# A change to a kernel

A Trainium2 kernel in raw Bass. Each change is traced through the code before it is run; then its result is given, and at the end why.

## The inputs

From the reference program:

~~~python
D_MODEL = 1024
BATCH = 1
SEQ = 1024
DEPTH = 1
DEC_BATCH = 1
DEC_SEQ = 32
PAST_LEN = 256
CHUNK = 64
N_HEADS_A = 16
N_KV_A = 2
HEAD_DIM_A = 64
GROUP_A = N_HEADS_A // N_KV_A
WINDOW = 128
WINDOW_CHUNKS = WINDOW // CHUNK
KV_WIN = min(WINDOW, PAST_LEN)
N_HEADS_B = 4
DQK_B = 128
DV_B = 256
D_FF = 2816
CONV_W = 3
LN_EPS = 1e-5
ALPHA = (2 * DEPTH) ** 0.25
BETA = (8 * DEPTH) ** -0.25
Q_A = N_HEADS_A * HEAD_DIM_A
KV_A_W = N_KV_A * HEAD_DIM_A
QK_B = N_HEADS_B * DQK_B
V_B = N_HEADS_B * DV_B
Z_PARTS = (Q_A, KV_A_W, KV_A_W, QK_B, QK_B, V_B, N_HEADS_B, N_HEADS_B, V_B, D_MODEL, D_MODEL)
Z_WIDTH = int(sum(Z_PARTS))
Z_OFFSETS = tuple(int(v) for v in np.cumsum(Z_PARTS)[:-1])
kernel_name = 'streaming_swa_mlstm_convffn_hybrid_step'
~~~

The reference program's inputs, by name, type and shape:

~~~text
x_prompt: float32 [1, 1024, 1024]
x_sample: float32 [1, 32, 1024]
cache_attn_k: float32 [1, 1, 128, 2, 64]
cache_attn_v: float32 [1, 1, 128, 2, 64]
state_mlstm_C: float32 [1, 1, 4, 256, 128]
state_mlstm_n: float32 [1, 1, 4, 128]
state_mlstm_m: float32 [1, 1, 4]
state_ffn_conv: float32 [1, 1, 2, 5632]
c_prompt: float32 [1, 1024]
c_sample: float32 [1, 1024]
w_ada: float32 [1, 1024, 6144]
b_ada: float32 [1, 6144]
w_in: float32 [1, 1024, 6408]
b_igate: float32 [1, 4]
b_fgate: float32 [1, 4]
attn_sinks: float32 [1, 16]
mlstm_norm_w: float32 [1, 1024]
w_proj_a: float32 [1, 1024, 1024]
w_proj_b: float32 [1, 1024, 1024]
w_out: float32 [1, 1024, 1024]
ln1_w: float32 [1, 1024]
ln1_b: float32 [1, 1024]
w_up: float32 [1, 1024, 5632]
b_up: float32 [1, 5632]
conv_w: float32 [1, 3, 5632]
conv_b: float32 [1, 5632]
w_down: float32 [1, 2816, 1024]
ln2_w: float32 [1, 1024]
ln2_b: float32 [1, 1024]
~~~

## The kernel

This version passes the check below. Parts that the changes do not touch are left out, as marked.

~~~python
from contextlib import ExitStack
import numpy as np
import concourse.bass as bass
from concourse import mybir
F32 = mybir.dt.float32
F32R = mybir.dt.float32r
ALU = mybir.AluOpType
ACT = mybir.ActivationFunctionType
AX = mybir.AxisListType
P = 128
D = 1024
KT = D // P
TP, TS = 1024, 32
T = TP + TS
NT = 3
NW = T // NT
CH = 64
NCH = TP // CH
BAND = 3 * CH
WIN = 128
HB, DV = 4, 256
LC = 128
NLC = TP // LC
UT = 5632 // P
FG = UT // 4
UW = T + 4
CW = UW - 2
ALPHA = 2.0 ** 0.25
EPS = 1e-5
KB_SCALE = 128.0 ** -0.5
# ... lines 31 to 37 stand in the diff
N_PANEL = P_FFN + 6 * FG
M_LN1 = P_FFN
M_FFN = M_LN1 + 1
# ... lines 41 to 49 stand in the diff
    eng.wait_ge(sem, v)
def build(nc, io):
    ctx = ExitStack()
    with ctx:
# ... lines 54 to 69 left out
        def after(name, shape, dt=F32):
            return at(name, shape, (place["end"] + 31) // 32 * 32, dt)
        raw = at("w_raw", [P, 2, D], o_raw)
        whl = at("w_hilo", [P, 2, 2, D], o_whl, F32R)
        XA = at("x_hilo_a", [P, 2, KT, T], o_A, F32R)
        XB = at("x_hilo_b", [P, 2, KT, T], o_B, F32R)
        XC = at("x_c", [P, KT, T], o_C)
        ST = at("stage", [P, 4, UW], o_S)
        small = at("small", [P, N_SMALL], o_M)
        ident = after("ident", [P, P])
        ones = after("ones", [P, P])
        mod = after("mod", [P, 6, KT, 2])
        der = after("der", [P, 6, KT])
# ... lines 83 to 87 left out
        kk = at("k_dup", [P, 2, TP + WIN + TS], o_B)
        vv = after("v_feat", [P, TP + WIN + TS])
# ... lines 90 to 136 left out
        fa = at("ffn_act", [P, 2, 2, 2, T], o_B, F32R)
        ub = after("u_rows", [P, 4, UW])
        fc = after("ffn_consts", [P, FG, 4, 8])
# ... lines 140 to 145 stand in the diff
        def sem(name):
            return ctx.enter_context(nc.semaphore(name))
        raw_in = [sem("raw_in0"), sem("raw_in1")]
        raw_used, split_begun, w_hi, w_ready, w_start = sem("raw_used"), sem("split_begun"), sem("w_hi"), sem("w_ready"), sem("w_start")
        acc_ready = [sem(f"acc_ready{n}") for n in range(NT)]
        acc_free = [sem(f"acc_free{n}") for n in range(NT)]
        c_in, x_in = sem("c_in"), [sem(f"x_in{i}") for i in range(2)]
        ada_in = [sem(f"ada_in{i}") for i in range(KT)]
        adaT_in = [sem(f"adaT_in{i}") for i in range(4)]
        cb_in, ada_used, ada_ev, ada_row, ada_col, adaT_used = (sem(n) for n in ("cb_in", "ada_used", "ada_ev", "ada_row", "ada_col", "adaT_used"))
        sl_e, sl_d = sem("sl_e"), sem("sl_d")
        h_tmp, h_hi, h_lo = sem("h_tmp"), sem("h_hi"), sem("h_lo")
        qkv_ev, kv_in, kv_out = sem("qkv_ev"), sem("kv_in"), sem("kv_out")
        st_rdy, s_rdy, s_used, mx_rdy, ex_rdy, pn_rdy = (sem(n) for n in ("st_rdy", "s_rdy", "s_used", "mx_rdy", "ex_rdy", "pn_rdy"))
        tr_rdy, pt_rdy, pv_rdy, o_used, v_tok = (sem(n) for n in ("tr_rdy", "pt_rdy", "pv_rdy", "o_used", "v_tok_rdy"))
        sp_cp = sem("sp_cp")
        sp_out = [sem("sp_out0"), sem("sp_out1")]
        ml_in, g_in, row_d, row_a, row_p, row_v = (sem(n) for n in ("ml_in", "g_in", "row_d", "row_a", "row_p", "row_v"))
        zc_in = [sem("zc_in0"), sem("zc_in1")]
        sr_rdy, kvt_rdy, d_rdy, wg_rdy, kv_rdy, p_rdy, nu_rdy, e_done, var_rdy, sd_rdy, hn_rdy, ht_rdy, ht_cp = (
            sem(n) for n in ("sr_rdy", "kvt_rdy", "d_rdy", "wg_rdy", "kv_rdy", "p_rdy", "nu_rdy", "e_done", "var_rdy", "sd_rdy",
                             "hn_rdy", "ht_rdy", "ht_cp"))
        hs_out, st_out = sem("hs_out"), sem("st_out")
        ya_hi, ya_lo = sem("ya_hi"), sem("ya_lo")
        og_in, hn_in, sg_rdy, yb_rdy, yb_hi, yb_lo = (sem(n) for n in ("og_in", "hn_in", "sg_rdy", "yb_rdy", "yb_hi", "yb_lo"))
# ... lines 171 to 178 stand in the diff
        def hslot(q):
            return ST[:, (q % 12) // 3, (q % 3) * NW:(q % 3 + 1) * NW]
        adaT_tmp = at("adaT_tmp", [P, 2, D], o_S + 8192)[:, :, :]
        def pieces(n):
            a, b = n * NW, (n + 1) * NW
            return [(a, b, 0)] if b <= TP else [(a, TP, 0), (TP, b, 1)]
        @block.sync
        def _(sp):
            for i in range(2):
                for m in range(KT):
                    wait(sp, ada_used, (i - 1) * KT + m + 1)
                    sp.dma_start(ada[:, m, :], io["w_ada"][i * KT + m]).then_inc(ada_in[m], 16)
            def panel_pair(i):
                for s in range(2):
                    wait(sp, raw_used, 2 * i + s - 1)
                    sp.dma_start(raw[:, s, :], io["w_panels"][bass.ds(i * 2 + s, 1), :, :].rearrange("o p n -> p (o n)"))\
                      .then_inc(raw_in[s], 16)
            panel_pair(0)
            with sp.Fori(1, N_PANEL // 2) as i:
# ... lines 198 to 207 stand in the diff
                    pool.wait_ge(w_hi, i * 2 + s + 1)
                    nc.gpsimd.tensor_tensor(whl[:, s, 1, :], raw[:, s, :], whl[:, s, 0, :].bitcast(F32), ALU.subtract)\
                      .then_inc(w_ready, 1)
# ... lines 211 to 218 stand in the diff
            def gemm_half(p, slot, n, half, rhs):
                if n == 0 and half == 0:
                    pe.wait_ge(w_ready, p + 1)
                if half == 0:
                    wait(pe, acc_free[n], p)
                for k in range(half * KT // 2, (half + 1) * KT // 2):
                    for j, (wi, xi) in enumerate(((0, 0), (0, 1), (1, 0))):
                        last = mm(acc[:, n, 0:NW], whl[:, slot, wi, k * P:(k + 1) * P], rhs[:, xi, k, n * NW:(n + 1) * NW],
                                  start=(k == 0 and j == 0), stop=(k == KT - 1 and j == 2))
                        if n == 0 and k == 0 and j == 0:
                            last.then_inc(w_start, 1)
                if half == 1:
                    last.then_inc(acc_ready[n], 1)
            def gemm(p, slot, n, rhs):
                for half in range(2):
                    gemm_half(p, slot, n, half, rhs)
# ... lines 235 to 259 left out
            def att_scores(c, a, par, g, w, kb):
                if g == 0:
                    pe.wait_ge(st_rdy, c + 1)
                wait(pe, s_used, a)
                if g == 0:
                    if w > kb:
                        nc.tensor.transpose(px[0:w - kb, 0, 384:512], vs[:, par, 0:w - kb], ident[:, :])
                    nc.tensor.transpose(px[0:kb, 1, 384:512], vs[:, par, w - kb:w], ident[:, :])
                for j in range(4):
                    last = mm(px[:, j // 2, (j % 2) * BAND:(j % 2) * BAND + w], qs[:, par, 4 * g + j, :], ks[:, par, g, 0:w],
                              start=True, stop=True, skip_group_check=True)
                last.then_inc(s_rdy, 1)
            def att_transpose(a, g, w, kb):
                pe.wait_ge(pn_rdy, a + 1)
                wait(pe, pt_rdy, a)
                for j in range(4):
                    if w > kb:
                        nc.tensor.transpose(px[0:w - kb, 2, j * P:(j + 1) * P], pb[:, g, j, 0:w - kb], ident[:, :])
                    last = nc.tensor.transpose(px[0:kb, 3, j * P:(j + 1) * P], pb[:, g, j, w - kb:w], ident[:, :])
                last.then_inc(tr_rdy, 1)
            def att_values(a, par, g, w, kb):
                pe.wait_ge(pt_rdy, a + 1)
                wait(pe, o_used, a)
                for e in range(2):
                    out = px[64 * e:64 * e + 64, 4, 0:4 * CH]
                    if w > kb:
                        mm(out, vt[0:w - kb, par, 0, g * 64:g * 64 + 64], pta[0:w - kb, :, 64 * e:64 * e + 64],
                           start=True, stop=False)
                    last = mm(out, vt[0:kb, par, 1, g * 64:g * 64 + 64], ptb[0:kb, :, 64 * e:64 * e + 64],
                              start=(w == kb), stop=True)
                last.then_inc(pv_rdy, 1)
            def att_chunk(c, par, w, kb, wp, kbp):
# ... lines 292 to 305 stand in the diff
            att_chunk(2, 0, BAND, CH, 2 * CH, CH)
            att_chunk(3, 1, BAND, CH, BAND, CH)
            with pe.Fori(2, NCH // 2) as i:
                att_chunk(i * 2, 0, BAND, CH, BAND, CH)
                att_chunk(i * 2 + 1, 1, BAND, CH, BAND, CH)
# ... lines 311 to 316 stand in the diff
                L = LC if c < NLC else TS
                nc.tensor.transpose(px[0:L, 0, 4 * c:4 * c + 4], rowC[:, c * LC:c * LC + L], ident[0:HB, 0:HB])
                nc.tensor.transpose(px[0:L, 0, 64 + 4 * c:68 + 4 * c], rowM[:, c * LC:c * LC + L], ident[0:HB, 0:HB])
            for h in range(HB):
                last = mm(px[:, 0, 128 + 9 * h:137 + 9 * h], sel[:, h, :], mprow[:, :], start=True, stop=True)
            last.then_inc(row_p, 1)
            def ml_unit(c, r, par, h, L):
# ... lines 324 to 334 stand in the diff
                if isinstance(c, int) and c == 0 and h == 0:
                    pe.wait_ge(row_v, 2)
                wait(pe, p_rdy, u)
                mm(px[0:L, 0, 0:L], z[:, h, 0:L], z[:, 4 + h, 0:L], start=True, stop=True)
                tok = slice(c * LC, c * LC + L) if isinstance(c, int) else bass.ds(c * LC, L)
                mm(px[:, 0, P:P + L], sel[:, h, :], rowR[:, tok], start=True, stop=True).then_inc(sr_rdy, 1)
                wait(pe, kv_rdy, u)
# ... lines 342 to 356 left out
            def ml_turn(c, b, L):
                if b == 0:
                    pe.wait_ge(hn_rdy, c + 1)
                wait(pe, ht_cp, c * 2 + b)
                for j in range(4):
                    last = nc.tensor.transpose(px[:, 4, j * P:j * P + L], hn[0:L, 2 * b + j // 2, (j % 2) * P:(j % 2) * P + P],
                                               ident[0:L, 0:L])
                last.then_inc(ht_rdy, 1)
            for c in range(2):
                for h in range(HB):
                    ml_unit(c, 0, c, h, LC)
            with pe.Fori(1, NLC // 2) as i:
                for par in range(2):
                    for h in range(HB):
# ... lines 371 to 394 stand in the diff
                for n in range(NT):
                    mm(px[:, n, 0:NW], ones[:, :], ST[:, 0, n * NW:(n + 1) * NW], start=True, stop=True).then_inc(ln_r, 1)
                    pe.wait_ge(acc_free[n], M)
                    mm(acc[:, n, 0:NW], ones[:, :], ST[:, 1, n * NW:(n + 1) * NW], start=True, stop=True).then_inc(acc_ready[n], 1)
            pe.wait_ge(mg_lo, KT)
# ... lines 400 to 408 stand in the diff
                for n in range(NT):
                    if first:
                        pe.wait_ge(h2_lo, KT * (n + 1))
                    pe.wait_ge(acc_free[n], M)
                    for k in range(KT):
                        for j, (wi, xi) in enumerate(((0, 0), (0, 1), (1, 0))):
                            last = mm(acc[:, n, 0:NW], whl[:, i % 2, wi, k * P:(k + 1) * P], XA[:, xi, k, n * NW:(n + 1) * NW],
                                      start=(k == 0 and j == 0), stop=(k == KT - 1 and j == 2))
# ... lines 417 to 423 stand in the diff
                    if m % 4 == 0:
                        pe.wait_ge(w_ready, pi + s + 1)
                    for n in range(NT):
                        pe.wait_ge(acc_free[n], M + m)
                        for k in range(2):
                            col = ((m % 4) * 2 + k) * P
                            for q, (wi, xi) in enumerate(((0, 0), (0, 1), (1, 0))):
                                last = mm(acc[:, n, 0:NW], whl[:, s, wi, col:col + P], fa[:, par, xi, k, n * NW:(n + 1) * NW],
                                          start=(k == 0 and q == 0), stop=(k == 1 and q == 2))
# ... lines 433 to 440 stand in the diff
                for i in range(4):
                    up(j * 6 + (P_FFN - 2 + i), j * 12 + (M_FFN - 8 + i), i)
                down(j * 6 + (P_FFN + 2), j * 12 + (M_FFN - 4), 1 - par, j - 1)
# ... lines 444 to 452 stand in the diff
            A = nc.scalar.activation
            act.dma_start(small[:, :], io["small"]).then_inc(c_in, 16)
            act.dma_start(ident[:, :], io["ident"]).then_inc(c_in, 16)
            act.dma_start(ones[:, :], io["ones"]).then_inc(c_in, 16)
            for i in range(2):
                act.dma_start(XC[:, 4 * i:4 * i + 4, :], io["x"][:, 4 * i:4 * i + 4, :]).then_inc(x_in[i], 16)
# ... lines 459 to 497 left out
            for p in range(KT, P_ATT):
                row = vv[:, :] if p == P_ATT - 1 else kk[:, p - KT, :]
                for n in range(NT):
                    dst = []
                    for a, b, s in pieces(n):
                        o = WIN * s
# ... lines 504 to 515 stand in the diff
                lo = TP if smp else None
                if isinstance(c, int):
                    qsl = slice(c * CH, c * CH + qn)
# ... lines 519 to 523 left out
                wait(act, s_rdy, c * 2 - 2)
# ... lines 525 to 539 left out
            def spill_take(M, n, slot):
                act.wait_ge(acc_ready[n], M + 1)
                A(ST[:, slot, n * NW:(n + 1) * NW], acc[:, n, 0:NW], ACT.Copy).then_inc(acc_free[n], 1)
            def spill_free(slot, rounds):
                wait(act, sp_out[slot], rounds * 16)
            def spill_store(q, slot):
                act.drain().then_inc(sp_cp, 1)
                act.wait_ge(sp_cp, q + 1)
                act.dma_start(io["zs"][bass.ds(q, 1), :, :].rearrange("o p n -> p (o n)"), ST[:, slot, 0:T]).then_inc(sp_out[slot], 16)
            def att_chunk(c, r, par, w, wp, kbp, wn):
                kb = TS if isinstance(c, int) and c == NCH else CH
# ... lines 551 to 558 left out
                att_exp(c * 2 + 1, 1, w)
                spill_take(c + P_ATT, 1, par)
                spill_take(c + P_ATT, 2, par)
# ... lines 562 to 567 stand in the diff
            act.dma_start(rowI, io["zs"][0, 0:HB, :]).then_inc(g_in, 16)
            act.dma_start(rowF, io["zs"][0, HB:2 * HB, :]).then_inc(g_in, 16)
            act.dma_start(rowE[:, :], io["rmask"]).then_inc(g_in, 16)
# ... lines 571 to 574 left out
            A(rowC[:, :], rowC[:, :], ACT.Exp, scale=-1.0).then_inc(row_a, 1)
# ... lines 576 to 588 left out
            act.wait_ge(kv_out, 16 * 8)
            act.dma_start(sel[:, :, :], io["sel"]).then_inc(ml_in, 16)
            act.dma_start(cmask[:, :], io["cmask"]).then_inc(ml_in, 16)
            act.dma_start(cst[:, 1, :, :], io["c_state"]).then_inc(ml_in, 16)
# ... lines 593 to 599 stand in the diff
                A(em_c[0:L, c, :], em_c[0:L, c, :], ACT.Exp, scale=-1.0)
            act.drain().then_inc(row_v, 1)
            def ml_unit(c, r, par, h, L):
                u = c * 4 + h
                smp = isinstance(c, int) and c == NLC
                first = isinstance(c, int) and c == 0
                act.wait_ge(d_rdy, u + 1)
                A(wd[0:L, 0:L], wd[0:L, 0:L], ACT.Exp)
                bias = mp_c[:, h, c:c + 1] if isinstance(c, int) else mp_c[:, h, bass.ds(c, 1)]
                A(gb[:, 0:L], rs[:, 0:L], ACT.Exp, bias=bias).then_inc(wg_rdy, 1)
# ... lines 610 to 612 left out
                wait(act, nu_rdy, u)
                A(va[0:L, 0:DV], px[0:L, 1, P:3 * P], ACT.Copy)
                act.drain()
                A(kw[0:L, :], px[0:L, 1, 0:P], ACT.Copy, scale=wks[0:L, :]).then_inc(kv_rdy, 1)
                if h in (1, 2) and not first:
                    ml_turn(c - 1, h - 1, LC)
                if h == 1 and not smp:
                    wait(act, nu_rdy, c * 4)
                    load_chunk(c + 1, 1 - par, TS if isinstance(c, int) and c == NLC - 1 else LC)
# ... lines 622 to 642 stand in the diff
                    wait(act, hs_out, c * 16)
                A(hT[:, 4 * b:4 * b + 4, 0:L], px[:, 4, :].rearrange("p (j q) -> p j q", j=4)[:, :, 0:L], ACT.Copy).then_inc(ht_cp, 1)
                if b == 1:
                    act.wait_ge(ht_cp, c * 2 + 2)
                    tok = slice(c * LC, c * LC + L) if isinstance(c, int) else bass.ds(c * LC, L)
                    act.dma_start(io["hs"][:, :, tok].rearrange("j p t -> p j t"), hT[:, :, 0:L]).then_inc(hs_out, 16)
# ... lines 649 to 655 left out
                        ml_unit(i * 2 + par, i, par, h, LC)
            for c in range(NLC - 2, NLC):
                for h in range(HB):
# ... lines 659 to 664 stand in the diff
            act.dma_start(io["c_out"].rearrange("s p h v -> p s h v"), cst[:, :, :, :]).then_inc(st_out, 16)
            act.dma_start(io["m_out"][0], rowM[:, TP - 1:TP]).then_inc(st_out, 16)
            act.dma_start(io["m_out"][1], rowM[:, T - 1:T]).then_inc(st_out, 16)
            act.wait_ge(sp_out[0], 16 * ((N_SPILL + 1) // 2))
            act.wait_ge(sp_out[1], 16 * (N_SPILL // 2))
            act.wait_ge(hs_out, 16 * (NLC + 1))
            act.wait_ge(st_out, 48)
            def load_gate(q0, m, s, used):
                wait(act, gt_used, used)
                act.dma_start(ST[:, 2 + s, 0:T], io["zs"][q0 + m]).then_inc(gt_in[s], 16)
# ... lines 675 to 690 left out
            for m in range(KT):
                act.wait_ge(gt_in[m % 2], 16 * (4 + m // 2 + 1))
                A(ST[:, 2 + m % 2, 0:T], ST[:, 2 + m % 2, 0:T], ACT.Sigmoid).then_inc(gt_rdy, 1)
                act.wait_ge(mg_rdy, m + 1)
                A(XA[:, 0, m, :], ST[:, 0, 0:T], ACT.Copy).then_inc(mg_hi, 1)
                if m + 2 < KT:
                    load_gate(Q_GB, m + 2, m % 2, KT + m + 1)
# ... lines 698 to 704 stand in the diff
                wait(act, gt_used, 2 * KT if m < 2 else 0)
                if m >= 2:
                    squares(0, m - 2)
                act.dma_start(ST[:, 2 + m % 2, 0:T], io["x"][:, m, :]).then_inc(xr_in[m % 2], 16)
            squares(0, KT - 2)
            squares(0, KT - 1)
            def ln_sqrt(ln):
                act.wait_ge(ln_v, ln + 1)
                A(lst[:, 2, :], lst[:, 2, :], ACT.Sqrt).then_inc(ln_s, 1)
            ln_sqrt(0)
            act.dma_start(fc[:, :, :, :], io["ffn_consts"]).then_inc(fc_in, 16)
            for n in range(NT):
                for k in range(KT):
                    q = n * KT + k
                    act.wait_ge(ln_t, q + 1)
                    if q >= 12:
                        act.wait_ge(h2_lo, q - 11)
# ... lines 722 to 730 stand in the diff
                wait(act, cv_d, j * 4 + i - 3)
                A(ub[:, i, TP + 2:TP + 4], fca[:, i, 5:7], ACT.Copy)
                for n in range(NT):
                    act.wait_ge(acc_ready[n], M + 1)
                    for a, b, s in pieces(n):
                        last = A(ub[:, i, 2 + a + 2 * s:2 + b + 2 * s], acc[:, n, a - n * NW:b - n * NW], ACT.Identity,
                                 bias=fca[:, i, 0:1])
                    last.then_inc(acc_free[n], 1)
                act.drain().then_inc(u_rdy, 1)
                wait(act, fa_lo, j * 2)
# ... lines 741 to 758 left out
            act.wait_ge(fc_in, 16)
            act.wait_ge(h2_lo, NT * KT)
# ... lines 761 to 764 left out
            act.wait_ge(cs_out, 1)
            act.dma_start(io["cs_out"], cs[:, :, :, :]).then_inc(cs_out, 16)
# ... lines 767 to 777 stand in the diff
        @block.vector
        def _(dve):
# ... lines 780 to 783 left out
            V.tensor_tensor(silu[:, 1, :, :], silu[:, 0, :, :], small[:, C_C:C_C + 16].rearrange("p (k s) -> p k s", s=2),
                            ALU.mult).then_inc(sl_d, 1)
# ... lines 786 to 792 left out
            def h_low(q):
                n, k = divmod(q, KT)
                dve.wait_ge(h_hi, q + 1)
                cols = slice(n * NW, (n + 1) * NW)
# ... lines 797 to 874 left out
            def att_chunk(c, par, w, wp):
                kb = TS if isinstance(c, int) and c == NCH else CH
# ... lines 877 to 928 left out
            def ml_unit(c, par, h, L):
                u = c * 4 + h
                ci = c if isinstance(c, int) else None
                def col(t, n=L):
                    return t[0:n, c, h:h + 1] if ci is not None else \
                        t[0:n, bass.ds(c, 1), h:h + 1].rearrange("p a b -> p (a b)")
                dve.wait_ge(sr_rdy, u + 1)
                V.tensor_copy(rs[:, 0:L], px[:, 0, P:P + L])
                dve.drain()
                V.scalar_tensor_tensor(wd[0:L, 0:L], rs[0:L, 0:L], col(at_c), cmask[0:L, 0:L], ALU.add, ALU.add).then_inc(d_rdy, 1)
                dve.wait_ge(wg_rdy, u + 1)
                V.scalar_tensor_tensor(pt[0:L, 0:L], px[0:L, 0, 0:L], KB_SCALE, wd[0:L, 0:L], ALU.mult, ALU.mult)
                V.tensor_tensor(qg[:, 0:L], zc[:, par, 4 + h, 0:L], gb[:, 0:L], ALU.mult)
                dve.drain().then_inc(p_rdy, 1)
                if h == 0 and ci != 0:
                    ml_norm(c - 1, LC)
                dve.wait_ge(nu_rdy, u + 1)
                s = 1 if ci == NLC else 0
                V.scalar_tensor_tensor(cst[:, s, h, :], cst[:, s, h, :], gb[:, L - 1:L], px[:, 3, 0:DV + 1], ALU.mult, ALU.add)
                V.tensor_scalar(dn[0:L, 0:1], px[0:L, 2, DV:DV + 1], -1.0, col(em_c), ALU.mult, ALU.max)
                dve.drain()
                V.tensor_tensor(dn[0:L, 0:1], dn[0:L, 0:1], px[0:L, 2, DV:DV + 1], ALU.max)
                dve.drain()
                V.reciprocal(dn[0:L, 1:2], dn[0:L, 0:1])
                dve.drain()
                V.tensor_scalar(hh[0:L, h, :], px[0:L, 2, 0:DV], dn[0:L, 1:2], None, ALU.mult)
                dve.drain().then_inc(e_done, 1)
                V.bn_stats(bst[0:L, h, :], hh[0:L, h, :])
                dve.drain()
                V.bn_aggr(mv[0:L, h, :], bst[0:L, h, :])
                if h == HB - 1:
                    dve.drain()
                    V.tensor_scalar(rstd[0:L, :], mv[0:L, :, 1], EPS, None, ALU.add).then_inc(var_rdy, 1)
# ... lines 962 to 973 left out
            with dve.Fori(1, NLC // 2) as i:
                for par in range(2):
                    for h in range(HB):
# ... lines 977 to 985 stand in the diff
                dve.wait_ge(hn_in, 16 * (m + 1))
                dve.wait_ge(sg_rdy, m + 1)
                V.scalar_tensor_tensor(ST[:, 0, 0:T], ST[:, 0, 0:T], small[:, C_NW + m:C_NW + m + 1], ST[:, 1, 0:T],
                                       ALU.mult, ALU.mult).then_inc(yb_rdy, 1)
                dve.wait_ge(yb_hi, m + 1)
                V.tensor_tensor(XB[:, 1, m, :], ST[:, 0, 0:T], XB[:, 0, m, :].bitcast(F32), ALU.subtract).then_inc(yb_lo, 1)
                dve.wait_ge(gt_rdy, m + 1)
                for n in range(NT):
                    dve.wait_ge(acc_ready[n], P_PA + m + 1)
# ... lines 995 to 997 left out
            for m in range(KT):
                dve.wait_ge(gt_rdy, KT + m + 1)
                for n in range(NT):
                    dve.wait_ge(acc_ready[n], P_PB + m + 1)
                    V.tensor_tensor(ST[:, 0, n * NW:(n + 1) * NW], acc[:, n, 0:NW], ST[:, 2 + m % 2, n * NW:(n + 1) * NW], ALU.mult)\
                     .then_inc(acc_free[n], 1)
                dve.drain().then_inc(gt_used, 1)
                V.tensor_tensor(ST[:, 0, 0:T], ST[:, 0, 0:T], XC[:, m, :], ALU.add).then_inc(mg_rdy, 1)
# ... lines 1006 to 1012 stand in the diff
                for n in range(NT):
                    dve.wait_ge(acc_ready[n], P_OUT + m + 1)
                    for a, b, s in pieces(n):
                        last = V.scalar_tensor_tensor(XC[:, m, a:b], acc[:, n, a - n * NW:b - n * NW], mod[:, 2, m, s:s + 1],
                                                      ST[:, 2 + m % 2, a:b], ALU.mult, ALU.add)
# ... lines 1018 to 1024 stand in the diff
                dve.drain()
                V.tensor_tensor(lst[:, 2, :], lst[:, 0, :], lst[:, 0, :], ALU.mult)
                dve.drain()
# ... lines 1028 to 1031 left out
                V.reciprocal(lst[:, 2, :], lst[:, 2, :]).then_inc(ln_v, 1)
                dve.wait_ge(ln_s, ln + 1)
# ... lines 1034 to 1037 left out
                for q in range(2):
                    V.tensor_tensor(ST[:, q, 0:TP].rearrange("p (c l) -> p c l", c=NLC),
                                    ident[:, :].unsqueeze(1).to_broadcast([P, NLC, LC]),
                                    lst[:, 3 + q, 0:NLC].unsqueeze(2).to_broadcast([P, NLC, LC]), ALU.mult)
# ... lines 1042 to 1052 stand in the diff
                if k == 0:
                    dve.wait_ge(ln_r, NT)
                    for b in range(NT):
                        dve.wait_ge(acc_ready[b], M_LN1 + 1)
                V.tensor_tensor(XC[:, k, cols], XC[:, k, cols], px[:, n, 0:NW], ALU.mult)
# ... lines 1058 to 1069 stand in the diff
                return fc[:, j, :, :] if isinstance(j, int) else fc[:, bass.ds(j, 1), :, :].rearrange("p o a b -> p (o a) b")
            def cout(j, i, a):
# ... lines 1072 to 1124 left out
            with dve.Fori(0, (FG - 1) // 2) as i:
                ffn_iter(i * 2 + 1, 1, i * 24 + (M_FFN + 8))
                ffn_iter(i * 2 + 2, 0, i * 24 + (M_FFN + 20))
            dve.drain().then_inc(cs_out, 1)
# ... lines 1129 to 1143 stand in the diff
    "c_state": (P, HB, DV + 1), "ffn_consts": (P, FG, 4, 8),
}
OUT_SHAPES = {
# ... lines 1147 to 1152 left out
def kernel(**inputs):
# ... lines 1154 to 1159 left out
    qa, ka, va, qb, kb, vb, ig, fg, og, ga, gb = np.split(w_in, cut, axis=1)
# ... lines 1161 to 1173 left out
    def cols(v):
# ... lines 1175 to 1214 left out
    io, feed = {}, {}
    for name, shape in IN_SHAPES.items():
        feed[f"in_{name}"] = np.ascontiguousarray(arrays[name].reshape(shape), dtype=f)
        io[name] = nc.dram_tensor(f"in_{name}", shape, F32, kind="ExternalInput").ap()
    for name, shape in OUT_SHAPES.items():
        io[name] = nc.dram_tensor(f"out_{name}", shape, F32, kind="ExternalOutput").ap()
    io["zs"] = nc.dram_tensor("z_spill", (N_SPILL, P, T), F32, kind="Internal").ap()
    io["hs"] = nc.dram_tensor("h_spill", (KT, P, T), F32, kind="Internal").ap()
# ... lines 1223 to 1236 left out
~~~

## The check

Each version is built for the chip and then run in the instruction-level simulator with its race detector on. The run must end, and the outputs must be finite and agree with the reference within bounds. A version can fail by a data race, a semaphore race, a deadlock, NaN or inf, wrong values, a read of memory that it has not written, or a refusal by the build. The simulator fills memory that was never written with NaN and refuses most reads of bytes that still belong to an earlier tile.

## Change 1, to the kernel above

~~~diff
--- before.py
+++ after.py
@@ -31,7 +31,7 @@
 P_ATT = 11
 P_ML = P_ATT + NCH + 1
 PPC = 3
-P_PA = P_ML + PPC * NLC
+P_PA = P_ML + 3 * KT
 P_PB = P_PA + KT
 P_OUT = P_PB + KT
 P_FFN = P_OUT + KT
@@ -41,9 +41,14 @@
 M_LN2 = M_FFN + 12 * FG
 N_SPILL = P_PA - P_ATT
 Q_O, Q_GB, Q_GA = 17, 25, 33
-PART0 = (0, 5, 9, 14, 18)
 C_BADA, C_L1W, C_L1B, C_L2W, C_L2B, C_NW, C_C, C_SINK, C_BI, C_BF, C_M0 = 0, 48, 56, 64, 72, 80, 88, 104, 112, 113, 114
 N_SMALL = 116
+LN2_DVE, LN2_POOL = (0, 1, 3, 4, 5, 7), (2, 6)
+LN2_ORDER = (0, 1, 3, 2, 4, 5, 7, 6)
+def ml_part(c):
+    if isinstance(c, int) and c >= NLC - 2:
+        return PPC * (NLC - 2) + 2 * (c - NLC + 2), (0, 3, 6, 9, 12)
+    return c * PPC, ((6, 9, 12, 15, 18) if isinstance(c, int) and c == 0 else (0, 5, 9, 14, 18))
 def wait(eng, sem, v):
     if isinstance(v, int) and v <= 0:
         return
@@ -140,6 +145,7 @@
         cs = after("conv_out", [P, FG, 4, 4])
         fca = after("consts_act", [P, 4, 8])
         fcd = after("consts_dve", [P, 4, 8])
+        lsum = after("ln_sums", [P, 2, T])
         assert place["end"] <= o_C
         acc = ctx.enter_context(nc.psum_tensor("acc", [P, NT, 512], F32))
         px = ctx.enter_context(nc.psum_tensor("px", [P, 5, 512], F32))
@@ -171,8 +177,8 @@
         gt_in = [sem("gt_in0"), sem("gt_in1")]
         gt_rdy, gt_used, mg_rdy, mg_hi, mg_lo = (sem(n) for n in ("gt_rdy", "gt_used", "mg_rdy", "mg_hi", "mg_lo"))
         xr_in = [sem("xr_in0"), sem("xr_in1")]
-        r_rdy, ln_sq, ln_squ, ln_v, ln_s, ln_dg, ln_r, ln_t = (sem(n) for n in ("r_rdy", "ln_sq", "ln_squ", "ln_v", "ln_s", "ln_dg", "ln_r", "ln_t"))
-        h2_t, h2_hi, h2_lo, fc_in = (sem(n) for n in ("h2_t", "h2_hi", "h2_lo", "fc_in"))
+        ln_s1, s1_add, sq_used, r_rdy, ln_sq, ln_squ, ln_v, ln_s, ln_dg, ln_r, ln_t, ln_bc, ln_p, ln_m = (sem(n) for n in ("ln_s1", "s1_add", "sq_used", "r_rdy", "ln_sq", "ln_squ", "ln_v", "ln_s", "ln_dg", "ln_r", "ln_t", "ln_bc", "ln_p", "ln_m"))
+        h2_hi, h2_lo, fc_in = (sem(n) for n in ("h2_hi", "h2_lo", "fc_in"))
         u_rdy, cv_a, cv_d, gl_rdy, pr_rdy, fa_hi, fa_lo = (sem(n) for n in ("u_rdy", "cv_a", "cv_d", "gl_rdy", "pr_rdy", "fa_hi", "fa_lo"))
         y_rdy, y_out, cs_out = sem("y_rdy"), sem("y_out"), sem("cs_out")
         block = ctx.enter_context(nc.Block())
@@ -198,10 +204,12 @@
                 panel_pair(i)
         @block.gpsimd
         def _(pool):
-            def split_pair(i):
+            def split_pair(i, both=False):
                 for s in range(2):
                     pool.wait_ge(raw_in[s], (i + 1) * 16)
-                    if not isinstance(i, int):
+                    if both:
+                        pool.wait_ge(ln_squ, 1)
+                    elif not isinstance(i, int):
                         pool.wait_ge(w_start, i * 2 + s)
                     pool.sem_inc(split_begun, 1)
                     nc.gpsimd.tensor_copy(whl[:, s, 0, :], raw[:, s, :]).then_inc(w_hi, 1)
@@ -211,8 +219,26 @@
                     pool.wait_ge(w_ready, i * 2 + s + 1)
                     pool.sem_inc(raw_used, 1)
             split_pair(0)
-            with pool.Fori(1, N_PANEL // 2) as i:
+            with pool.Fori(1, P_FFN // 2) as i:
                 split_pair(i)
+            split_pair(P_FFN // 2, both=True)
+            for q in range(NT * KT):
+                n, k = divmod(q, KT)
+                cols = slice(n * NW, (n + 1) * NW)
+                pool.wait_ge(h2_hi, q + 1)
+                nc.gpsimd.tensor_tensor(XA[:, 1, k, cols], hslot(q), XA[:, 0, k, cols].bitcast(F32), ALU.subtract).then_inc(h2_lo, 1)
+            with pool.Fori(P_FFN // 2 + 1, N_PANEL // 2) as i:
+                split_pair(i)
+            for k in range(1, KT - 1):
+                pool.wait_ge(r_rdy, KT + k + 1)
+                wait(pool, s1_add, k - 1)
+                nc.gpsimd.tensor_tensor(lsum[:, 0, :], XC[:, 0, :] if k == 1 else lsum[:, 0, :], XC[:, k, :], ALU.add)\
+                  .then_inc(s1_add if k < KT - 2 else ln_s1, 1)
+            pool.wait_ge(ln_bc, 2)
+            for i, k in enumerate(LN2_POOL):
+                nc.gpsimd.tensor_tensor(XC[:, k, :], XC[:, k, :], lsum[:, 0, :], ALU.mult).then_inc(ln_m, 1)
+                pool.wait_ge(ln_m, i + 1)
+                nc.gpsimd.tensor_tensor(XC[:, k, :], XC[:, k, :], lsum[:, 1, :], ALU.add).then_inc(ln_p, 1)
         @block.tensor
         def _(pe):
             mm = nc.tensor.matmul
@@ -292,14 +318,18 @@
                 slot = (P_ATT + par) % 2
                 first = isinstance(c, int) and c == 0
                 for g in range(2):
+                    if first and g == 0:
+                        for half in range(2):
+                            gemm_half(P_ATT, slot, 0, half, XA)
+                        att_scores(0, 0, 0, 0, w, kb)
+                        gemm_half(P_ATT, slot, 1, 0, XA)
+                        continue
                     before = (c * 2 - 1, 1 - par, 1, wp, kbp) if g == 0 else (c * 2, par, 0, w, kb)
                     att_scores(c, c * 2 + g, par, g, w, kb)
                     gemm_half(c + P_ATT, slot, *divmod(3 * g, 2), XA)
-                    if g or not first:
-                        att_transpose(before[0], before[2], before[3], before[4])
+                    att_transpose(before[0], before[2], before[3], before[4])
                     gemm_half(c + P_ATT, slot, *divmod(3 * g + 1, 2), XA)
-                    if g or not first:
-                        att_values(*before)
+                    att_values(*before)
                     gemm_half(c + P_ATT, slot, *divmod(3 * g + 2, 2), XA)
             att_chunk(0, 0, CH, CH, 0, 0)
             att_chunk(1, 1, 2 * CH, CH, CH, CH)
@@ -311,6 +341,8 @@
             att_chunk(NCH, 0, WIN + TS, TS, BAND, CH)
             att_transpose(2 * NCH + 1, 1, WIN + TS, TS)
             att_values(2 * NCH + 1, 0, 1, WIN + TS, TS)
+            for n in range(NT):
+                gemm(P_ML, P_ML % 2, n, XA)
             pe.wait_ge(row_d, 2)
             pe.wait_ge(ml_in, 16 * 3)
             for c in range(NLC + 1):
@@ -324,11 +356,13 @@
                 u = c * 4 + h
                 z = zc[:, par, :, :]
                 smp = isinstance(c, int) and c == NLC
-                part = [] if smp else list(range(PART0[h], PART0[h + 1]))
+                q0, cuts = ml_part(c)
+                part = list(range(cuts[h], cuts[h + 1]))
                 def share(n):
                     for i in part[:n]:
                         b = i // 6
-                        gemm_half(c * PPC + (P_ML + b), (P_ML + par + b) % 2, *divmod(i % 6, 2), XA)
+                        slot = (P_ML + b + (q0 if isinstance(c, int) else par)) % 2
+                        gemm_half(q0 + (P_ML + b), slot, *divmod(i % 6, 2), XA)
                     del part[:n]
                 if h == 0:
                     pe.wait_ge(zc_in[par], (r + 1) * 16)
@@ -371,24 +405,31 @@
                         ml_unit(i * 2 + par, i, par, h, LC)
             for h in range(HB):
                 ml_unit(NLC, NLC // 2, 0, h, TS)
-            for b in range(2):
-                ml_turn(NLC, b, TS)
-            def panels8(p0, rhs):
-                with pe.Fori(0, KT // 2) as i:
+            def panels8(p0, rhs, first=0):
+                with pe.Fori(first, KT // 2) as i:
                     for s in range(2):
                         for n in range(NT):
                             gemm(i * 2 + (p0 + s), (p0 + s) % 2, n, rhs)
-            pe.wait_ge(ya_lo, KT)
-            panels8(P_PA, XA)
+            for n in range(NT):
+                pe.wait_ge(ya_lo, KT * (n + 1))
+                gemm(P_PA, P_PA % 2, n, XA)
+            for b in range(2):
+                ml_turn(NLC, b, TS)
+            for n in range(NT):
+                gemm(P_PA + 1, (P_PA + 1) % 2, n, XA)
+            panels8(P_PA, XA, 1)
             pe.wait_ge(yb_lo, KT)
             panels8(P_PB, XB)
-            def ln_sum(ln, k):
-                for bank, src, ready in ((3, XC[:, k, :], r_rdy), (4, ST[:, k % 2, 0:T], ln_sq)):
-                    pe.wait_ge(ready, KT * ln + k + 1)
-                    for c in range(NLC + 1):
-                        L = LC if c < NLC else TS
-                        last = mm(px[0:L, bank, c:c + 1], src[:, c * LC:c * LC + L], ones[:, 0:1],
-                                  start=(k == 0 and c == 0), stop=(k == KT - 1), skip_group_check=True)
+            def ln_sum(ln):
+                k = KT - 1
+                for tail, src, ready, counts in ((0, (lsum[:, 0, :], lsum[:, 1, :]), (ln_s1, sq_used), (ln + 1, (KT - 2) * (ln + 1))),
+                                                (1, (XC[:, k, :], ST[:, k % 2, 0:T]), (r_rdy, ln_sq), (KT * (ln + 1), KT * (ln + 1)))):
+                    for q in range(2):
+                        pe.wait_ge(ready[q], counts[q])
+                        for c in range(NLC + 1):
+                            L = LC if c < NLC else TS
+                            last = mm(px[0:L, 3 + q, c:c + 1], src[q][:, c * LC:c * LC + L], ones[:, 0:1],
+                                      start=(tail == 0 and c == 0), stop=(tail == 1), skip_group_check=True)
                 last.then_inc(ln_squ, 1)
             def ln_spread(M, ln):
                 pe.wait_ge(ln_dg, ln + 1)
@@ -400,9 +441,7 @@
             for m in range(KT):
                 for n in range(NT):
                     gemm(P_OUT + m, (P_OUT + m) % 2, n, XA)
-                    if n == 1 and m >= 1:
-                        ln_sum(0, m - 1)
-            ln_sum(0, KT - 1)
+            ln_sum(0)
             ln_spread(M_LN1, 0)
             def up(pi, M, i, first=False):
                 pe.wait_ge(w_ready, pi + 1)
@@ -417,7 +456,7 @@
                             if n == 0 and k == 0 and j == 0:
                                 last.then_inc(w_start, 1)
                     last.then_inc(acc_ready[n], 1)
-            def down(pi, M, par, j, each=None):
+            def down(pi, M, par, j):
                 pe.wait_ge(fa_lo, j * 2 + 2)
                 for m in range(KT):
                     s = m // 4
@@ -433,8 +472,6 @@
                                 if m % 4 == 0 and n == 0 and k == 0 and q == 0:
                                     last.then_inc(w_start, 1)
                         last.then_inc(acc_ready[n], 1)
-                    if each:
-                        each(m)
             for i in range(4):
                 up(P_FFN + i, M_FFN + i, i, first=(i == 0))
             def ffn_iter(j, par):
@@ -444,9 +481,8 @@
             with pe.Fori(0, (FG - 1) // 2) as i:
                 ffn_iter(i * 2 + 1, 1)
                 ffn_iter(i * 2 + 2, 0)
-            down(P_FFN + 6 * FG - 2, M_FFN + 12 * FG - 8, 0, FG - 1, each=lambda m: m >= 2 and ln_sum(1, m - 2))
-            ln_sum(1, KT - 2)
-            ln_sum(1, KT - 1)
+            down(P_FFN + 6 * FG - 2, M_FFN + 12 * FG - 8, 0, FG - 1)
+            ln_sum(1)
             ln_spread(M_LN2, 1)
         @block.scalar
         def _(act):
@@ -504,12 +540,6 @@
                         dst.append((row[:, a + o:b + o], a - n * NW, b - n * NW))
                     take(p, n, dst)
             act.drain().then_inc(qkv_ev, 1)
-            act.wait_ge(qkv_ev, 1)
-            act.wait_ge(kv_in, 48)
-            for j in range(2):
-                for s, a in ((0, TP - WIN), (1, TP + TS)):
-                    act.dma_start(io["k_out"][j, s], kk[0:64, j, a:a + WIN]).then_inc(kv_out, 16)
-                    act.dma_start(io["v_out"][j, s], vv[64 * j:64 * j + 64, a:a + WIN]).then_inc(kv_out, 16)
             def att_stage(c, par, w):
                 smp = isinstance(c, int) and c == NCH
                 qn = TS if smp else CH
@@ -562,6 +592,12 @@
                 spill_store(c, par)
             act.wait_ge(ada_ev, 2)
             att_stage(0, 0, CH)
+            act.wait_ge(qkv_ev, 1)
+            act.wait_ge(kv_in, 48)
+            for j in range(2):
+                for s, a in ((0, TP - WIN), (1, TP + TS)):
+                    act.dma_start(io["k_out"][j, s], kk[0:64, j, a:a + WIN]).then_inc(kv_out, 16)
+                    act.dma_start(io["v_out"][j, s], vv[64 * j:64 * j + 64, a:a + WIN]).then_inc(kv_out, 16)
             att_chunk(0, 0, 0, CH, 0, 0, 2 * CH)
             att_chunk(1, 0, 1, 2 * CH, CH, CH, BAND)
             act.wait_ge(sp_out[0], 16)
@@ -593,7 +629,22 @@
             def load_chunk(c, par, L):
                 tok = slice(c * LC, c * LC + L) if isinstance(c, int) else bass.ds(c * LC, L)
                 act.dma_start(zc[:, par, :, 0:L], io["zs"][1:17, :, tok].rearrange("q p t -> p q t")).then_inc(zc_in[par], 16)
+            def ml_spill(c, r, par, b, n):
+                q0 = ml_part(c)[0]
+                if isinstance(c, int):
+                    slot = (Q_O + q0 + b) % 2
+                    earlier = (Q_O + q0 + b) // 2
+                else:
+                    slot = (Q_O + par + b) % 2
+                    earlier = r * PPC + (Q_O + PPC * par + b) // 2
+                if n == 0:
+                    spill_free(slot, earlier)
+                spill_take(q0 + (P_ML + b), n, slot)
+                if n == NT - 1:
+                    spill_store(q0 + (Q_O + b), slot)
             load_chunk(0, 0, LC)
+            for n in range(NT):
+                ml_spill(0, 0, 0, 0, n)
             act.wait_ge(row_v, 1)
             for c in range(NLC + 1):
                 L = LC if c < NLC else TS
@@ -622,21 +673,10 @@
                 if h == 3:
                     act.wait_ge(var_rdy, c + 1)
                     A(rstd[0:L, :], rstd[0:L, :], ACT.Sqrt).then_inc(sd_rdy, 1)
-                if smp:
-                    act.wait_ge(acc_ready[NT - 1], P_PA)
-                    for k in (2 * h, 2 * h + 1):
-                        A(XA[:, 0, k, :], XC[:, k, :], ACT.Copy).then_inc(ya_hi, 1)
-                    return
-                for i in range(PART0[h], PART0[h + 1]):
-                    if i % 2 == 0:
-                        continue
-                    b, n = i // 6, (i % 6) // 2
-                    slot = (1 + par + b) % 2
-                    if n == 0:
-                        spill_free(slot, r * PPC + (17 + PPC * par + b - slot) // 2)
-                    spill_take(c * PPC + (P_ML + b), n, slot)
-                    if n == 2:
-                        spill_store(c * PPC + (17 + b), slot)
+                q0, cuts = ml_part(c)
+                for i in range(cuts[h], cuts[h + 1]):
+                    if i % 2:
+                        ml_spill(c, r, par, i // 6, (i % 6) // 2)
             def ml_turn(c, b, L):
                 act.wait_ge(ht_rdy, c * 2 + b + 1)
                 if b == 0:
@@ -659,6 +699,10 @@
                     ml_unit(c, NLC // 2 - 1, c % 2, h, LC)
             for h in range(HB):
                 ml_unit(NLC, NLC // 2, 0, h, TS)
+            for n in range(NT):
+                act.wait_ge(acc_ready[n], P_PA)
+                for k in range(KT):
+                    A(XA[:, 0, k, n * NW:(n + 1) * NW], XC[:, k, n * NW:(n + 1) * NW], ACT.Copy).then_inc(ya_hi, 1)
             for b in range(2):
                 ml_turn(NLC, b, TS)
             act.wait_ge(e_done, 4 * NLC + 4)
@@ -698,7 +742,7 @@
             def squares(ln, k):
                 act.wait_ge(r_rdy, KT * ln + k + 1)
                 if k >= 2:
-                    act.wait_ge(ln_squ, KT * ln + k - 1)
+                    act.wait_ge(sq_used, (KT - 2) * ln + max(1, k - 2))
                 A(ST[:, k % 2, 0:T], XC[:, k, :], ACT.Square).then_inc(ln_sq, 1)
             act.wait_ge(mg_lo, KT)
             for m in range(KT):
@@ -722,9 +766,10 @@
                     for a, b, s in pieces(n):
                         last = A(hslot(q)[:, a - n * NW:b - n * NW], XC[:, k, a:b], ACT.Identity, scale=der[:, s, k:k + 1],
                                  bias=der[:, 2 + s, k:k + 1])
-                    last.then_inc(h2_t, 1)
-                    act.wait_ge(h2_t, q + 1)
-                    A(XA[:, 0, k, n * NW:(n + 1) * NW], hslot(q), ACT.Copy).then_inc(h2_hi, 1)
+                    for a, b, s in pieces(n):
+                        last = A(XA[:, 0, k, a:b], XC[:, k, a:b], ACT.Identity, scale=der[:, s, k:k + 1],
+                                 bias=der[:, 2 + s, k:k + 1])
+                    last.then_inc(h2_hi, 1)
             def fgroup(j):
                 return fc[:, j, :, :] if isinstance(j, int) else fc[:, bass.ds(j, 1), :, :].rearrange("p o a b -> p (o a) b")
             def ffn_up(j, M, par, i):
@@ -767,11 +812,18 @@
             for k in range(KT):
                 squares(1, k)
             ln_sqrt(1)
-            for k in range(KT):
-                act.wait_ge(ln_t, NT * KT + k + 1)
+            for n in range(NT):
+                act.wait_ge(acc_ready[n], M_LN2 + 1)
+            last = A(lsum[:, 1, :].rearrange("p (n w) -> p n w", n=NT), acc[:, :, 0:NW], ACT.Copy)
+            last.then_inc(ln_bc, 1)
+            for k in LN2_ORDER:
+                if k in LN2_POOL:
+                    act.wait_ge(ln_p, LN2_POOL.index(k) + 1)
+                else:
+                    act.wait_ge(ln_t, NT * KT + LN2_DVE.index(k) + 1)
                 A(XC[:, k, :], XC[:, k, :], ACT.Identity, scale=small[:, C_L2W + k:C_L2W + k + 1],
                   bias=small[:, C_L2B + k:C_L2B + k + 1]).then_inc(y_rdy, 1)
-                act.wait_ge(y_rdy, k + 1)
+                act.wait_ge(y_rdy, LN2_ORDER.index(k) + 1)
                 act.dma_start(io["y"][:, k, :], XC[:, k, :]).then_inc(y_out, 16)
             act.wait_ge(y_out, 16 * KT)
             act.wait_ge(cs_out, 17)
@@ -977,9 +1029,12 @@
                         ml_unit(i * 2 + par, par, h, LC)
             for h in range(HB):
                 ml_unit(NLC, 0, h, TS)
-                for k in (2 * h, 2 * h + 1):
-                    dve.wait_ge(ya_hi, k + 1)
-                    V.tensor_tensor(XA[:, 1, k, :], XC[:, k, :], XA[:, 0, k, :].bitcast(F32), ALU.subtract).then_inc(ya_lo, 1)
+            for n in range(NT):
+                cols = slice(n * NW, (n + 1) * NW)
+                for k in range(KT):
+                    dve.wait_ge(ya_hi, n * KT + k + 1)
+                    V.tensor_tensor(XA[:, 1, k, cols], XC[:, k, cols], XA[:, 0, k, cols].bitcast(F32), ALU.subtract)\
+                     .then_inc(ya_lo, 1)
             ml_norm(NLC, TS)
             dve.drain()
             for m in range(KT):
@@ -1006,7 +1061,18 @@
                 dve.wait_ge(mg_hi, m + 1)
                 V.tensor_tensor(XA[:, 1, m, :], ST[:, 0, 0:T], XA[:, 0, m, :].bitcast(F32), ALU.subtract).then_inc(mg_lo, 1)
                 dve.drain()
+            def ln_add(k):
+                last = V.tensor_tensor(lsum[:, 0, :], XC[:, 0, :] if k == 1 else lsum[:, 0, :], XC[:, k, :], ALU.add)
+                if k == KT - 2:
+                    last.then_inc(ln_s1, 1)
+            def ln_add_square(ln, k):
+                dve.wait_ge(ln_sq, KT * ln + k + 1)
+                V.tensor_tensor(lsum[:, 1, :], ST[:, 0, 0:T] if k == 1 else lsum[:, 1, :], ST[:, k % 2, 0:T], ALU.add)\
+                 .then_inc(sq_used, 1)
             for m in range(KT):
+                if m >= 2:
+                    ln_add(m - 1)
+                    ln_add_square(0, m - 1)
                 dve.wait_ge(xr_in[m % 2], 16 * (m // 2 + 1))
                 V.tensor_scalar(ST[:, 2 + m % 2, 0:T], ST[:, 2 + m % 2, 0:T], ALPHA, None, ALU.mult)
                 dve.drain()
@@ -1018,7 +1084,7 @@
                     last.then_inc(acc_free[n], 1)
                 dve.drain().then_inc(r_rdy, 1)
             def ln_scales(ln):
-                dve.wait_ge(ln_squ, KT * (ln + 1))
+                dve.wait_ge(ln_squ, ln + 1)
                 for q in range(2):
                     V.tensor_copy(lst[:, q, 0:NLC], px[:, 3 + q, 0:NLC])
                     V.tensor_copy(lst[0:TS, q, NLC:NLC + 1], px[0:TS, 3 + q, NLC:NLC + 1])
@@ -1042,11 +1108,6 @@
                     V.tensor_scalar(ST[:, q, TP:T], ident[:, 0:TS], lst[:, 3 + q, NLC:NLC + 1], None, ALU.mult)
                 dve.drain().then_inc(ln_dg, 1)
             ln_scales(0)
-            def h2_low(q):
-                n, k = divmod(q, KT)
-                cols = slice(n * NW, (n + 1) * NW)
-                dve.wait_ge(h2_hi, q + 1)
-                V.tensor_tensor(XA[:, 1, k, cols], hslot(q), XA[:, 0, k, cols].bitcast(F32), ALU.subtract).then_inc(h2_lo, 1)
             for q in range(NT * KT):
                 n, k = divmod(q, KT)
                 cols = slice(n * NW, (n + 1) * NW)
@@ -1058,12 +1119,9 @@
                 dve.drain()
                 last = V.tensor_tensor(XC[:, k, cols], XC[:, k, cols], acc[:, n, 0:NW], ALU.add)
                 last.then_inc(ln_t, 1)
-                if q >= 2:
-                    h2_low(q - 2)
                 if k == KT - 1:
                     dve.drain().then_inc(acc_free[n], 1)
-            h2_low(NT * KT - 2)
-            h2_low(NT * KT - 1)
+            dve.wait_ge(h2_hi, NT * KT)
             for k in range(KT):
                 V.tensor_scalar(XC[:, k, :], XC[:, k, :], der[:, 4, k:k + 1], der[:, 5, k:k + 1], ALU.mult, ALU.add)
             def fgroup(j):
@@ -1129,15 +1187,17 @@
             for m in range(KT):
                 ffn_take(M_FFN + 12 * FG - 8, m)
                 dve.drain().then_inc(r_rdy, 1)
+                if m >= 2:
+                    ln_add_square(1, m - 1)
             ln_scales(1)
             dve.wait_ge(ln_r, 2 * NT)
-            for n in range(NT):
-                dve.wait_ge(acc_ready[n], M_LN2 + 1)
-            for k in range(KT):
-                row = XC[:, k, :].rearrange("p (n w) -> p n w", n=NT)
-                V.tensor_tensor(row, row, px[:, 0:NT, 0:NW], ALU.mult)
-                dve.drain()
-                V.tensor_tensor(row, row, acc[:, :, 0:NW], ALU.add).then_inc(ln_t, 1)
+            V.tensor_copy(lsum[:, 0, :].rearrange("p (n w) -> p n w", n=NT), px[:, 0:NT, 0:NW])
+            dve.drain().then_inc(ln_bc, 1)
+            dve.wait_ge(ln_bc, 2)
+            for k in LN2_DVE:
+                V.tensor_tensor(XC[:, k, :], XC[:, k, :], lsum[:, 0, :], ALU.mult)
+                dve.drain()
+                V.tensor_tensor(XC[:, k, :], XC[:, k, :], lsum[:, 1, :], ALU.add).then_inc(ln_t, 1)
 IN_SHAPES = {
     "w_panels": (N_PANEL, P, D), "w_ada": (16, P, D), "w_adaT": (32, P, D), "c_bc": (P, 2, D), "x": (P, KT, T), "small": (P, N_SMALL), "ident": (P, P), "ones": (P, P),
     "alibi": (P, 8, BAND), "k_cache": (P, 2, WIN), "v_cache": (P, WIN), "rmask": (HB, T), "sel": (HB, HB, P), "cmask": (P, P),
~~~

### Trace

Step 1. Inventory of the diff, in order.
- Constants: `P_PA = P_ML + 3 * KT`, new `LN2_*` orders, and `ml_part(c)` replacing `PART0`.
- SBUF: `lsum` [P, 2, T]. Semaphores: `ln_s1`, `s1_add`, `sq_used`, `ln_bc`, `ln_p`, `ln_m` added, `h2_t` gone.
- Pool: `split_pair(both)`, the low halves of h2 (`h2_lo`), the LN2 sums of `XC`, and the LN2 multiply and add through `lsum` for tiles 2 and 6.
- PE attention: chunk 0 reordered. After attention, a whole `gemm(P_ML, ...)` is added.
- PE `ml_unit`: `q0, cuts = ml_part(c)`, new slot and panel formulas, and parts for the sample chunk too.
- PE later: P_PA split by n, `ln_sum` reduced to two sources per bank, `each` removed.
- ACT: k_out/v_out DMAs moved, `ml_spill` added, the XA copy of `ya` by n, `sq_used` waits, h2 hi written from XC directly, LN2 tail.
- DVE: `ya_lo` by n, `ln_add`, `ln_add_square`, LN2 tail through `lsum`.

Step 2. Constants. KT = 8 and NLC = 8, so P_ML = 11 + 16 + 1 = 28 and P_PA = 52 as before. P_FFN = 76 and `P_FFN // 2` = 38. N_SPILL = 41. Nothing moves.

Step 3. `lsum` takes 2 * 1056 * 4 = 8448 bytes per partition, guarded by `assert place["end"] <= o_C`. The addresses are in left-out lines, so the total cannot be formed.

Step 4. Attention chunk 0 on PE. For g = 0 it issues halves (0,0), (0,1), the scores, then (1,0). For g = 1 it issues `divmod(3,2)` = (1,1), then (2,0), (2,1). All six halves appear once and in order. Closed.

Step 5. The moved k_out/v_out DMAs. `att_stage(0, 0, CH)` now runs ahead of `act.wait_ge(qkv_ev, 1)`. Does it read kk before ACT's writes land? The `act.drain().then_inc(qkv_ev, 1)` still precedes it on ACT. The DMAs keep both waits, and `act.wait_ge(kv_out, 16 * 8)` remains. Closed as far as the printed lines go.

Step 6. The panel ahead of time. PE runs panel 28 through `gemm(P_ML, P_ML % 2, n, XA)`, which waits for `acc_free[n]` >= 28, and slot 0 matches panel parity. ACT takes it in `ml_spill(0, 0, 0, 0, n)`: q0 = 0, slot = 17 % 2 = 1, earlier = 17 // 2 = 8, which counts stores 1, 3, ..., 15 on slot 1. The store goes to zs[17]. Consistent.

Step 7. The intended schedule of `ml_part` with integer c. Chunk 0: parts 6..17, panels 29 and 30. Chunks 1 to 5: three panels each, 31 to 45. Chunk 6: q0 = 18, parts 0..11, panels 46 and 47. Chunk 7: q0 = 20, panels 48 and 49. Chunk 8: q0 = 22, panels 50 and 51. Together with panel 28 that makes 24, ending at 51 = P_PA - 1.

Step 8. Do both engines call `ml_part` with the same kind of c? The special case needs `isinstance(c, int) and c >= NLC - 2`. ACT has `for c in range(NLC - 2, NLC):`, so chunks 6 and 7 are integers there. PE has `for c in range(2):`, then `with pe.Fori(1, NLC // 2) as i:` with `ml_unit(i * 2 + par, i, par, h, LC)`. That is i = 1, 2, 3, so c = 2..7, all register expressions. The Fori line stands outside every hunk, and the diff's context goes straight from the loop body to `ml_unit(NLC, NLC // 2, 0, h, TS)`. So no integer chunk 6 or 7 exists on PE.

Step 9. PE's schedule for those chunks uses `c * PPC, (0, 5, 9, 14, 18)`.
- Chunk 6: q0 = 18, parts 0..17, panels 46, 47, 48.
- Chunk 7: q0 = 21, parts 0..17, panels 49, 50, 51.
- Chunk 8 (integer): q0 = 22, panels 50 and 51 a second time.

PE therefore demands 6 panels in chunks 6 and 7 while ACT takes 4 there.

Step 10. Do the waits absorb the difference? `gemm_half` has `if half == 0: wait(pe, acc_free[n], p)`. ACT raises `acc_free[n]` once per `spill_take`, so the value is p + 1 after panel p is taken.
- Chunk 6, PE h = 2, parts 9..13: i = 12 is panel 48, n = 0, waiting for acc_free[0] >= 48. ACT's chunk 6 cuts (0,3,6,9,12) reach panel 47, n = 0, at i = 7 in h = 2. This one can be met within the chunk, unless left-out lines tie ACT's unit to PE's later work.
- Chunk 7, PE h = 0: i = 0 is panel 49, waiting for acc_free[0] >= 49. ACT takes panel 48, n = 0, at i = 1 at the end of its own chunk 7, h = 0. The left-out order of `share` calls decides whether this alone sticks.
- Chunk 7, PE h = 2: i = 12 is panel 21 + 28 + 2 = 51, n = 0, half 0, waiting for acc_free[0] >= 51. By the end of chunk 7 ACT has taken only up to panel 49, so acc_free[0] = 50.

Step 11. Can ACT reach panel 50 without PE? Panel 50 belongs to ACT's chunk 8, h = 0, where `ml_spill` stands at the end of the unit, after `act.wait_ge(d_rdy, 33)` (u = 32). DVE posts that only after `dve.wait_ge(sr_rdy, u + 1)` = 33. PE raises sr_rdy once per unit at the matmul on `rowR`, and the 33rd increment is in `ml_unit(NLC, ...)`. That comes after every unit of chunk 7 in PE's program order, since MATMULs run in order and the PE wait is ahead of it. The cycle is PE on acc_free[0] >= 51, ACT on d_rdy >= 33, DVE on sr_rdy >= 33, PE. ACT actually sticks sooner: its chunk 7 h = 3 unit needs sr_rdy 32, also behind PE's h = 2 parts.

Step 12. Might the left-out `share` calls postpone part 12? `part` is local to each unit, and the slice for h = 2 must be issued in that unit for panels to be complete. PE issues part 12 of this chunk nowhere else, so the wait lies in the h = 2 unit, ahead of the h = 3 unit.

Step 13. Would the duplicated panels race first? The second runs of 50 and 51 would push w_start beyond its meaning and let Pool overwrite `whl` early. They come after the stuck wait, so they are never reached.

Step 14. Remaining places, briefly. Pool's `both=True` pair waits for `ln_squ`, which is raised at the first layer norm. LN sums: six `sq_used` per norm match `(KT - 2) * (ln + 1)`. `s1_add` reaches 5 and orders Pool's chain for k = 2..6. The LN2 order indices match the `ln_m`, `ln_p` and `ln_t` counts. All of it lies after the stall.

Step 15. Weighing. The forecast rests on one certain mismatch: PE treats chunks 6 and 7 as three-panel register chunks, while ACT takes two panels in each. PE's wait for acc_free[0] >= 51 in chunk 7 cannot be met on any schedule. No earlier race is visible in the printed lines. The run should stop in a deadlock inside the mLSTM phase.

Verdict before the run: it deadlocks (chance of passing: 3 in 100).

### Result

The version deadlocked.

~~~text
DeadlockException: Deadlock detected!
simulate(): machine quiescent with 44 timeline(s) still parked — deadlock:
  core 0 I-10263: parked on SemWait { wait: SyncWait { sync_type: semaphore, id: 102, ant_name: Some("raw_used"), wait_mode: sem_ge_reg, wait_value: None, wait_reg: Some("SP_tmp_153") }, receive_overhead_ns: 0 }
  core 0 I-200: parked on SemWait { wait: SyncWait { sync_type: semaphore, id: 106, ant_name: Some("w_start"), wait_mode: sem_ge_reg, wait_value: None, wait_reg: Some("Pool_tmp_197") }, receive_overhead_ns: 8 }
  core 0 I-2785: parked on SemWait { wait: SyncWait { sync_type: semaphore, id: 111, ant_name: Some("acc_free1"), wait_mode: sem_ge_reg, wait_value: None, wait_reg: Some("PE_tmp_2631") }, receive_overhead_ns: 29 }
~~~

## Trying a fix

Steps 8 and 9 found it: PE has no integer chunks 6 and 7. The message parks PE at a register wait on acc_free1, so likely at a surplus n = 1 half earlier than step 10's final stall; raw_used and w_start follow. PE needs ACT's split of chunks.

~~~diff
--- before.py
+++ after.py
@@ -400,8 +400,11 @@
                 for h in range(HB):
                     ml_unit(c, 0, c, h, LC)
-            with pe.Fori(1, NLC // 2) as i:
+            with pe.Fori(1, NLC // 2 - 1) as i:
                 for par in range(2):
                     for h in range(HB):
                         ml_unit(i * 2 + par, i, par, h, LC)
+            for c in range(NLC - 2, NLC):
+                for h in range(HB):
+                    ml_unit(c, NLC // 2 - 1, c % 2, h, LC)
             for h in range(HB):
                 ml_unit(NLC, NLC // 2, 0, h, TS)
~~~

PE now issues panels 46 to 51 two per chunk with the cuts of ACT, so each panel runs once and every acc_free wait matches an earlier take. With r = 3 the zc_in waits keep their counts, and integer chunks 0 and 1 already use this path. The left-out share calls, the space for lsum and the unrun layer-norm handoffs could still hide a second fault, but their printed counts agree. Chance of passing: 83 in 100.

The patched version passed the check.

The run confirms that the printed mismatch was the whole failure and that no later handoff fails in the simulator; it does not show which wait stalled first, and the patched version was not run on a chip. The patch cures the fault: PE and ACT share one schedule, with no added wait and nothing of the change given up. Its two edits, the shorter loop and the added integer chunks, were tested only together. The placing of the stall was marked likely, since the `share` calls are left out.

## Why change 1 failed

The rule: PE must run each panel once and in the order in which ACT takes it, and no take that PE waits for may depend on PE work behind that wait. Here that is kept by deriving the same panels and cuts for a chunk on both engines. Before the change, `c * PPC` and `PART0` gave the same schedule to an integer and to a loop register, so the differing loops did no harm. `ml_part(c)` made the type matter. The first wait that cannot be met at all is panel 48, n = 1, in chunk 6, h = 3. The semaphore cycle lies in the program, so a chip would hang too (not run).

The trace in hindsight. Step 8 decided it: PE's chunks 6 and 7 are register expressions, ACT's are integers. Step 9's panel counts hold.

Steps 10 and 11 make acc_free[0] >= 51 at h = 2 of chunk 7 the decisive stall, and step 15 rests on "PE's wait for acc_free[0] >= 51". That wait is unmeetable but never reached: acc_free[1] >= 48 at h = 3 of chunk 6, part 14, already cannot be met, since ACT takes panel 47, n = 1, only at the end of its h = 3 unit. Step 11's "ACT actually sticks sooner: its chunk 7 h = 3 unit" is also false: ACT cannot pass its chunk 6 h = 3 unit, which needs var_rdy 7, and DVE raises that only after nu_rdy 28, which PE raises behind its own wait.

Step 10's doubt about acc_free[0] >= 49 rests on left-out `share` calls, and so does the placing of the stall in chunk 6. Steps 3 and 5 also rest partly on left-out lines; the patched version passed with both places unchanged.

To carry over. When a schedule helper branches on `isinstance(c, int)`, list for each engine that calls it which chunks arrive as Python integers and which as loop registers. Then compare the panel numbers and free counts of both sides from the first chunk that differs.
